# Keeping the last GLA head's gated output on chip for the first output projection

A Trainium2 kernel in raw Bass, reviewed for correctness before it was run.

## The reference

~~~python
import math
import jax, jax.numpy as jnp
from jax import lax
import numpy as np
D_MODEL = 1024
BATCH = 1
SEQ = 1024
DEPTH = 2
DEC_BATCH = 8
DEC_SEQ = 4
PAST_LEN = 512
PAGE_SIZE = 128
N_A = DEPTH // 2
N_B = DEPTH - N_A
H_A = 4
DK_A = D_MODEL // 2 // H_A
DV_A = D_MODEL // H_A
KA = H_A * DK_A
VA = H_A * DV_A
GATE_RANK = 16
GATE_NORMALIZER = 16.0
GLA_CHUNK = 64
IN_A = 2 * KA + 2 * VA + GATE_RANK
H_B = 8
DQK_B = D_MODEL // (2 * H_B)
DV_B = 2 * DQK_B
QB = H_B * 2 * DQK_B
ZB = H_B * DV_B
Q_BLOCK = 128
EPS = 1e-6
kernel_name = "yoco_gla_diffattn_step"
def rms_norm(x, g):
    x32 = x.astype(jnp.float32)
    y = x32 * lax.rsqrt(jnp.mean(x32 * x32, axis=-1, keepdims=True) + EPS)
    return (y * g.astype(jnp.float32)).astype(x.dtype)
def ada_mod(x, c, g, w_ada, b_ada, n):
    mod = jax.nn.silu(c) @ w_ada + b_ada
    parts = [p[:, None, :] for p in jnp.split(mod, n, axis=-1)]
    h = rms_norm(x, g) * (1.0 + parts[1]) + parts[0]
    return h, parts[2:]
def gla_recurrence(q, k, v, logg, s0):
    b_, t_ = q.shape[:2]
    c_ = math.gcd(t_, GLA_CHUNK)
    n_ = t_ // c_
    def to_chunks(a):
        return a.reshape(b_, n_, c_, *a.shape[2:]).swapaxes(0, 1)
    causal = jnp.tril(jnp.ones((c_, c_), bool))[None, :, :, None, None]
    def step(s, inp):
        qc, kc, vc, gc = inp
        cum = jnp.cumsum(gc, axis=1)
        o_inter = jnp.einsum('bthk,bhkv->bthv', qc * jnp.exp(cum), s)
        rel = jnp.where(causal, cum[:, :, None] - cum[:, None, :], -jnp.inf)
        attn = jnp.einsum('bthk,bshk,btshk->bhts', qc, kc, jnp.exp(rel))
        o_intra = jnp.einsum('bhts,bshv->bthv', attn, vc)
        last = cum[:, -1]
        s_new = jnp.exp(last)[..., None] * s + jnp.einsum(
            'bshk,bshv->bhkv', kc * jnp.exp(last[:, None] - cum), vc)
        return s_new, o_inter + o_intra
    s_fin, o = lax.scan(step, s0, (to_chunks(q), to_chunks(k), to_chunks(v), to_chunks(logg)))
    return o.swapaxes(0, 1).reshape(b_, t_, H_A, DV_A), s_fin
def gla_block(x, c, s0, norm_g, ada_w, ada_b, w_in, w_g2, b_g, onorm_g, w_out):
    f32 = jnp.float32
    h, (gate,) = ada_mod(x, c, norm_g, ada_w, ada_b, 3)
    b_, t_, _ = h.shape
    q, k, v, z, glow = jnp.split(h @ w_in, [KA, 2 * KA, 2 * KA + VA, 2 * KA + 2 * VA], axis=-1)
    q = q.reshape(b_, t_, H_A, DK_A).astype(f32) * (DK_A ** -0.5)
    k = k.reshape(b_, t_, H_A, DK_A).astype(f32)
    v = v.reshape(b_, t_, H_A, DV_A).astype(f32)
    logg = (jax.nn.log_sigmoid((glow @ w_g2 + b_g).astype(f32)) / GATE_NORMALIZER).reshape(b_, t_, H_A, DK_A)
    o, s_fin = gla_recurrence(q, k, v, logg, s0.astype(f32))
    o = rms_norm(o, onorm_g).reshape(b_, t_, VA).astype(x.dtype)
    out = (o * jax.nn.silu(z)) @ w_out
    return x + gate * out, s_fin.astype(s0.dtype)
def shared_kv(x, c, g_kv, ada_w_kv, ada_b_kv, w_k, w_v, g_k):
    h, _ = ada_mod(x, c, g_kv, ada_w_kv, ada_b_kv, 2)
    b_, t_, _ = h.shape
    k = rms_norm((h @ w_k).reshape(b_, t_, H_B, 2, DQK_B), g_k)
    v = (h @ w_v).reshape(b_, t_, H_B, DV_B)
    return k, v
def diff_scores(q, k, q_pos, k_pos):
    s = jnp.einsum('bqhcd,bkhcd->bhcqk', q, k, preferred_element_type=jnp.float32) * (DQK_B ** -0.5)
    slopes = 2.0 ** (-8.0 * jnp.arange(1, H_B + 1, dtype=jnp.float32) / H_B)
    dist = (q_pos[:, None] - k_pos[None, :]).astype(jnp.float32)
    s = s - (slopes[:, None, None] * dist)[None, :, None]
    return jnp.where(k_pos[None, :] <= q_pos[:, None], s, -jnp.inf)
def diff_weights(s, lam):
    p = jax.nn.softmax(s, axis=-1)
    return p[:, :, 0] - lam * p[:, :, 1]
def diff_attn_prompt(q, k, v, lam):
    b_, t_ = q.shape[:2]
    nb = t_ // Q_BLOCK
    k_pos = jnp.arange(t_)
    v32 = v.astype(jnp.float32)
    qb = q.reshape(b_, nb, Q_BLOCK, H_B, 2, DQK_B).swapaxes(0, 1)
    def block(args):
        qi, i = args
        q_pos = i * Q_BLOCK + jnp.arange(Q_BLOCK)
        w = diff_weights(diff_scores(qi, k, q_pos, k_pos), lam)
        return jnp.einsum('bhqk,bkhe->bqhe', w, v32)
    o = lax.map(block, (qb, jnp.arange(nb)))
    return o.swapaxes(0, 1).reshape(b_, t_, H_B, DV_B)
def diff_attn_sample(q, k_new, v_new, k_past, v_past, lam):
    t_ = q.shape[1]
    past = k_past.shape[1]
    q_pos = past + jnp.arange(t_)
    s = jnp.concatenate([diff_scores(q, k_past, q_pos, jnp.arange(past)),
                         diff_scores(q, k_new, q_pos, q_pos)], axis=-1)
    w = diff_weights(s, lam)
    return (jnp.einsum('bhqk,bkhe->bqhe', w[..., :past], v_past.astype(jnp.float32))
            + jnp.einsum('bhqk,bkhe->bqhe', w[..., past:], v_new.astype(jnp.float32)))
def diff_block(x, c, attend, lam, lam_init, norm_g, ada_w, ada_b, w_in, g_q, g_sub, w_out):
    h, (gate,) = ada_mod(x, c, norm_g, ada_w, ada_b, 3)
    b_, t_, _ = h.shape
    q, z = jnp.split(h @ w_in, [QB], axis=-1)
    q = rms_norm(q.reshape(b_, t_, H_B, 2, DQK_B), g_q)
    o = attend(q, lam)
    o = rms_norm(o, g_sub) * (1.0 - lam_init)
    out = (o.reshape(b_, t_, ZB).astype(x.dtype) * jax.nn.silu(z)) @ w_out
    return x + gate * out
def setup_inputs(seed: int = 0) -> dict:
    key = jax.random.key(seed)
    keys = iter(jax.random.split(key, 48))
    f32 = jnp.float32
    def nrm(shape, scale):
        return jax.random.normal(next(keys), shape, f32) * scale
    def gain(shape):
        return 1.0 + nrm(shape, 0.02)
    D = D_MODEL
    n_pages = PAST_LEN // PAGE_SIZE
    n_pool = (DEC_BATCH * n_pages * 5 + 3) // 4
    perm = jax.random.permutation(next(keys), n_pool)[: DEC_BATCH * n_pages]
    page_table = perm.reshape(DEC_BATCH, n_pages).astype(jnp.int32)
    return {
        "x_prompt": nrm((BATCH, SEQ, D), 1.0),
        "x_sample": nrm((DEC_BATCH, DEC_SEQ, D), 1.0),
        "c_prompt": nrm((BATCH, D), 1.0),
        "c_sample": nrm((DEC_BATCH, D), 1.0),
        "state_gla": nrm((N_A, DEC_BATCH, H_A, DK_A, DV_A), 1.0),
        "cache_k": nrm((n_pool, PAGE_SIZE, H_B, 2, DQK_B), 1.0),
        "cache_v": nrm((n_pool, PAGE_SIZE, H_B, DV_B), 1.0),
        "page_table": page_table,
        "norm_a": gain((N_A, D)),
        "ada_w_a": nrm((N_A, D, 3 * D), 0.5 * D ** -0.5),
        "ada_b_a": nrm((N_A, 3 * D), 0.01),
        "w_in_a": nrm((N_A, D, IN_A), D ** -0.5),
        "w_g2_a": nrm((N_A, GATE_RANK, KA), GATE_RANK ** -0.5),
        "b_g_a": nrm((N_A, KA), 0.1),
        "onorm_a": gain((N_A, DV_A)),
        "w_out_a": nrm((N_A, VA, D), VA ** -0.5),
        "norm_kv": gain((D,)),
        "ada_w_kv": nrm((D, 2 * D), 0.5 * D ** -0.5),
        "ada_b_kv": nrm((2 * D,), 0.01),
        "w_k": nrm((D, QB), D ** -0.5),
        "w_v": nrm((D, ZB), D ** -0.5),
        "g_k": gain((DQK_B,)),
        "norm_b": gain((N_B, D)),
        "ada_w_b": nrm((N_B, D, 3 * D), 0.5 * D ** -0.5),
        "ada_b_b": nrm((N_B, 3 * D), 0.01),
        "w_in_b": nrm((N_B, D, QB + ZB), D ** -0.5),
        "g_q": gain((N_B, DQK_B)),
        "lambda_q1": nrm((N_B, DQK_B), 0.1),
        "lambda_k1": nrm((N_B, DQK_B), 0.1),
        "lambda_q2": nrm((N_B, DQK_B), 0.1),
        "lambda_k2": nrm((N_B, DQK_B), 0.1),
        "subln_b": gain((N_B, DV_B)),
        "w_out_b": nrm((N_B, ZB, D), ZB ** -0.5),
    }
def reference(x_prompt, x_sample, c_prompt, c_sample, state_gla, cache_k, cache_v, page_table,
              norm_a, ada_w_a, ada_b_a, w_in_a, w_g2_a, b_g_a, onorm_a, w_out_a,
              norm_kv, ada_w_kv, ada_b_kv, w_k, w_v, g_k,
              norm_b, ada_w_b, ada_b_b, w_in_b, g_q, lambda_q1, lambda_k1, lambda_q2, lambda_k2,
              subln_b, w_out_b):
    f32 = jnp.float32
    yp, ys = x_prompt, x_sample
    s0_prompt = jnp.zeros((x_prompt.shape[0], H_A, DK_A, DV_A), state_gla.dtype)
    gla_p, gla_s = [], []
    for l in range(N_A):
        prm = (norm_a[l], ada_w_a[l], ada_b_a[l], w_in_a[l], w_g2_a[l], b_g_a[l], onorm_a[l], w_out_a[l])
        yp, sp = gla_block(yp, c_prompt, s0_prompt, *prm)
        ys, ss = gla_block(ys, c_sample, state_gla[l], *prm)
        gla_p.append(sp)
        gla_s.append(ss)
    kp, vp = shared_kv(yp, c_prompt, norm_kv, ada_w_kv, ada_b_kv, w_k, w_v, g_k)
    ks, vs = shared_kv(ys, c_sample, norm_kv, ada_w_kv, ada_b_kv, w_k, w_v, g_k)
    nb_, n_pages = page_table.shape
    past = n_pages * PAGE_SIZE
    k_past = cache_k[page_table].reshape(nb_, past, H_B, 2, DQK_B)
    v_past = cache_v[page_table].reshape(nb_, past, H_B, DV_B)
    for j in range(N_B):
        lam_init = 0.8 - 0.6 * math.exp(-0.3 * (N_A + j))
        lam = (jnp.exp(jnp.sum(lambda_q1[j].astype(f32) * lambda_k1[j].astype(f32)))
               - jnp.exp(jnp.sum(lambda_q2[j].astype(f32) * lambda_k2[j].astype(f32))) + lam_init)
        prm = (norm_b[j], ada_w_b[j], ada_b_b[j], w_in_b[j], g_q[j], subln_b[j], w_out_b[j])
        yp = diff_block(yp, c_prompt, lambda q, lm: diff_attn_prompt(q, kp, vp, lm), lam, lam_init, *prm)
        ys = diff_block(ys, c_sample, lambda q, lm: diff_attn_sample(q, ks, vs, k_past, v_past, lm),
                        lam, lam_init, *prm)
    return (yp, ys, jnp.stack(gla_p), jnp.stack(gla_s), kp, vp, ks, vs)
_drawn_inputs = setup_inputs
def setup_inputs(seed=0):
    import zlib
    import numpy as np
    out = dict(_drawn_inputs(seed))
    spreads = {}
    factors = {'onorm_a': 8.0,
     'norm_kv': 2.987,
     'ada_b_kv': 4.321,
     'g_k': 3.582,
     'norm_b': 8.0,
     'ada_b_b': 8.0,
     'g_q': 8.0,
     'lambda_q1': 2.689,
     'lambda_k1': 3.353,
     'lambda_q2': 3.958,
     'lambda_k2': 200.0,
     'subln_b': 63.335}
    for name, (base, spread) in spreads.items():
        noise = np.random.default_rng([zlib.crc32(name.encode()), seed]).standard_normal(out[name].shape)
        drawn = base * np.exp(spread * noise) if base else spread * noise
        out[name] = __import__('jax').numpy.asarray(drawn.astype(out[name].dtype))
    for name, factor in factors.items():
        out[name] = (out[name] * factor).astype(out[name].dtype)
    return out
~~~

## The kernel before

This version passed the check below.

Parts that the change does not touch are left out, as marked.

~~~python
from contextlib import ExitStack
import numpy as np
import concourse.bass as bass
from concourse import mybir
F32 = mybir.dt.float32
F32R = mybir.dt.float32r
I32 = mybir.dt.int32
ALU = mybir.AluOpType
ACT = mybir.ActivationFunctionType
AX = mybir.AxisListType
P = 128
D = 1024
KC = D // P
TP = 1024
NT = TP // P
SB, SL = 8, 4
TS = SB * SL
T = TP + TS
NC = SB + 1
THIRD = T // 3
HA, DK, DV = 4, 128, 256
RANK = 16
HB, DQ, DE = 8, 64, 128
PAST, PAGE = 512, 128
NPG = PAST // PAGE
EPS = 1e-6
LEVELS = [64, 32, 16, 8, 4, 2, 1]
NL = len(LEVELS)
SLEV = [5, 6]
SR = 2 * TS
NEG = -1.0e30
V_ADA, V_NORM_A, V_NORM_KV, V_NORM_B, V_BG, V_ONORM, V_SUBLN, V_GQ, V_GK, V_N = 0, 64, 72, 80, 88, 92, 94, 95, 96, 97
M_A, M_KV, M_B, M_N = 0, 24, 40, 64
def apart(eng, passed):
    eng.sem_inc(passed, 1)
def thirds(ap):
    return [ap[:, THIRD * j:THIRD * (j + 1)] for j in range(3)]
def bcast(ap, *shape):
    return ap.broadcast_to(list(shape))
def build(nc, A, OUT, SCR):
    g = ExitStack()
    with g:
        def sb(name, shape, ctx=g, dt=F32):
            return ctx.enter_context(nc.sbuf_tensor(name, shape, dt))
        def sem(name, ctx=g):
            return ctx.enter_context(nc.semaphore(name))
# ... lines 47 to 51 left out
        K = {"sem": shared}
# ... lines 53 to 69 left out
        with ExitStack() as c:
# ... lines 71 to 73 left out
            ps = c.enter_context(nc.psum_tensor("no_ps", [P, 4, 512], F32))
# ... lines 75 to 79 left out
class Norm:
# ... lines 81 to 85 left out
    def act_square(self, eng, k):
        if k >= 3:
            eng.wait_ge(self.sq_used, self.use * (KC - 1) + k - 2)
        self.nc.scalar.activation(self.acc[:] if k == 0 else self.sq[:, k % 2, :], self.src[:, k, :], ACT.Square).then_inc(self.sq_ready, 1)
    def dve_add(self, eng, k, slot, first=False):
        eng.wait_ge(self.sq_ready, k + (self.use * KC + 1))
# ... lines 92 to 118 left out
    def dve_samples(self, eng, tmp):
# ... lines 120 to 126 left out
        for n, (dst, a, b) in enumerate(self.affine):
            bv = bcast(mod[:, b:b + KC, 1:NC].unsqueeze(3), P, KC, SB, SL)
            self.nc.vector.tensor_tensor(dst[:, :, TP:T].rearrange("p k (b t) -> p k b t", b=SB), tmp[:, n], bv, ALU.add).then_inc(self.s_mul, 1)
def setup(nc, A, SCR, K):
    with ExitStack() as c:
        sem = lambda n: K["sem"]("su_" + n)
        tile = lambda n, s: c.enter_context(nc.sbuf_tensor("su_" + n, s, F32))
        psT = c.enter_context(nc.psum_tensor("su_psT", [P, 2, 512], F32))
        psM = c.enter_context(nc.psum_tensor("su_psM", [P, 2, 512], F32))
        psS = c.enter_context(nc.psum_tensor("su_psS", [P, 4, 512], F32))
# ... lines 137 to 144 left out
        XB = 3
# ... lines 146 to 165 left out
        GROUPS = 3
        TABS = 20
# ... lines 168 to 175 left out
        with nc.Block() as block:
            @block.sync
            def _(sp):
                sp.dma_start(ident[:], A["ident"]).then_inc(s_id, 16)
                sp.dma_start(ones[:], A["ones"]).then_inc(s_tab, 16)
                sp.sem_inc(s_wfree, 4)
# ... lines 182 to 204 left out
            def _(pe):
                pe.wait_ge(s_id, 16)
                for t in range(NT + 1):
# ... lines 208 to 217 left out
                    if t == 2:
                        pe.wait_ge(s_tab, 16 * TABS)
                        nc.tensor.transpose(psM[:, 0, 0:V_N], rows[:], ident[0:V_N, 0:V_N]).then_inc(s_vecT, 1)
                        pe.wait_ge(s_csil, 1)
                        for k in range(KC):
# ... lines 223 to 273 left out
            def _(dve):
# ... lines 275 to 322 left out
                norm.dve_samples(dve, tmp)
                def low(k):
                    if k == 0:
                        dve.wait_ge(norm.s_mul, 4)
                    dve.wait_ge(s_hi, k + 1)
                    nc.vector.tensor_tensor(K["Hl"][:, k, :], xT[:, k, :], K["Hh"][:, k, :], ALU.subtract).then_inc(s_lo, 1)
                for k in range(KC - 2):
# ... lines 330 to 333 left out
def gla(nc, A, OUT, SCR, K):
    MODS, MS = 10, 2
    with ExitStack() as c:
        sem = lambda n: K["sem"]("gl_" + n)
        tile = lambda n, s: c.enter_context(nc.sbuf_tensor("gl_" + n, s, F32))
        psP = c.enter_context(nc.psum_tensor("gl_psP", [P, 2, 512], F32))
        psL = c.enter_context(nc.psum_tensor("gl_psL", [P, 4, 512], F32))
        psO = c.enter_context(nc.psum_tensor("gl_psO", [P, 512], F32))
        psK = c.enter_context(nc.psum_tensor("gl_psK", [P, 512], F32))
        part = lambda n, s: c.enter_context(nc.sbuf_tensor("gl_" + n, s, F32R))
        raw, wh, wl = [K["w0"], K["w1"]], part("w_high", [P, 2, KC, P]), part("w_low", [P, 2, KC, P])
        wlow, lowh, lowl = K["wlow"], part("wlow_high", [P, KC, RANK]), part("wlow_low", [P, KC, RANK])
        Q_TILE, K_TILE, Z_TILE, V_TILE, TILES = 0, 1, 2, 4, 6
        SPLITS = KC + 1
# ... lines 348 to 369 left out
        X = K["B2"]
# ... lines 371 to 390 left out
                                                   sem("o_normed"), sem("o_gated"))
        s_wm = [sem(f"w_mod_in{b}") for b in range(MS)]
        wkv, wb = A["ada_w_kv"].rearrange("(k p) n -> p k n", p=P), A["ada_w_b"].rearrange("(k p) n -> p k n", p=P)
        def mod_tile(i, n):
            return i * 4 + (M_KV + n) if n < 4 else i * 6 + (M_B + n - 4)
        win = A["w_in_a"].rearrange("(k p) n -> p k n", p=P)
        CH = NT + 1
        V_UNITS = {(0, 2): 17, (2, 4): 18, (4, 5): 19, (5, 6): 20, (6, 7): 22, (7, 8): 24, (8, 9): 26}
        M_UNITS = [15, 16, 21, 23, 25, 27, 28, 29, 30, 31]
        M_CHUNK = [[], [2], [3], [4], [5], [6], [7], [], [8, 9]]
        UNITS = 32
        lvl = lambda ap, L: ap.rearrange("p (n a l) -> p n a l", a=2, l=L)
        def over_heads(eng, head):
            with eng.Fori(0, HA - 1) as i:
                head(i, False)
            head(HA - 1, True)
        with nc.Block() as block:
            @block.sync
            def _(sp):
                for dst, name in ((masks, "masks"), (smasks, "smasks"), (restart, "restart"), (rowsel, "rowsel")):
                    sp.dma_start(dst[:], A[name]).then_inc(s_const, 16)
                with sp.Fori(0, HA) as i:
                    sp.dma_start(sst[:], A["state_gla"][:, bass.ds(i, 1), :, :].rearrange("b h k v -> k (b h) v")).then_inc(s_sin, 16)
                    sp.wait_ge(s_st, 8 * i + 8)
                    sp.dma_start(OUT["state_p"][bass.ds(i, 1), :, :].rearrange("h k v -> k (h v)"), state[:, (NT - 1) % 2, :]).then_inc(s_pout, 16)
                    sp.wait_ge(s_sst, 8 * i + 8)
                    sp.dma_start(OUT["state_s"][:, bass.ds(i, 1), :, :].rearrange("b h k v -> k (b h) v"), sst[:]).then_inc(s_sout, 16)
                    sp.wait_ge(s_sout, 16 * (i + 1))
                    sp.wait_ge(s_g2, 2 * i + 4)
                    apart(sp, passed["sp"])
                    sp.dma_start(SCR["G"].rearrange("(k p) t -> p k t", p=P)[:, bass.ds(2 * i, 2), :], Gs).then_inc(s_pout, 16)
                for b in range(2):
                    sp.wait_ge(s_lo, SPLITS + TILES * HA)
                    sp.dma_start(K[f"w{b}"][:], A["w_out_a"].rearrange("(k p) n -> p k n", p=P)[:, :, b * P:(b + 1) * P]).then_inc(
                        K["sem"](f"op_w_in{b}"), 16)
                sp.wait_ge(s_pout, 32 * HA)
            @block.gpsimd
            def _(pool):
                nc.gpsimd.memset(one[:], 1.0).then_inc(s_set, 1)
                def load(i, n):
                    pool.wait_ge(s_lo, TILES * i + (SPLITS + n - 1))
                    apart(pool, passed["pool"])
                    first, step = ((0, P), (512, P), (2048, DV), (2048 + P, DV), (1024, DV), (1024 + P, DV))[n]
                    pool.dma_start(raw[n % 2][:], win[:, :, bass.ds(i * step + first, P)]).then_inc(s_w[n % 2], 16)
                def load_g2(i):
                    pool.wait_ge(s_proj, i * UNITS + 9)
                    apart(pool, passed["pool"])
                    pool.dma_start(wg2[:], A["w_g2_a"][:, bass.ds(i * DK, DK)]).then_inc(s_g2in, 16)
                def head(i, last):
                    for n in range(Z_TILE, TILES):
                        load(i, n)
                    for n in range(MODS):
                        pool.wait_ge(s_proj, i * UNITS + (UNITS + M_UNITS[n - MS] if n >= MS else M_UNITS[n - MS]) + 1)
                        apart(pool, passed["pool"])
                        src = wkv[:, :, bass.ds(i * 4 * P + n * P, P)] if n < 4 else wb[:, :, bass.ds(i * 6 * P + (n - 4) * P, P)]
                        pool.dma_start(wm[:, n % MS], src).then_inc(s_wm[n % MS], 16)
                        if n == 3 and not last:
# ... lines 448 to 450 left out
                load_g2(0)
                over_heads(pool, head)
            @block.tensor
            def _(pe):
# ... lines 455 to 459 left out
                H, W = (Hh, Hl), (wh, wl)
# ... lines 461 to 471 left out
                def project(i, unit, n):
                    mm = products(psP[:, bank(i, unit), 0:THIRD], lambda a, k: W[a][:, n % 2, k, :], lambda b, k: thirds(H[b][:, k, :])[unit % 3])
                    mm.then_inc(s_proj, 1)
                def head(i, last):
                    def project_v(lo, hi):
                        b = bank(i, V_UNITS[(lo, hi)])
# ... lines 478 to 529 left out
                    for j in range(3):
                        b = bank(i, 6 + j)
                        nc.tensor.matmul(psP[:, b, 0:THIRD], wg2[:], thirds(low[:])[j], start=True, stop=True).then_inc(s_proj, 1)
                    for u in range(6):
                        if u % 3 == 0:
# ... lines 535 to 597 left out
            def _(act):
                A_ = nc.scalar.activation
                def high(i, n, unit):
                    act.wait_ge(s_w[n % 2], i * 48 + 16 * (n // 2 + 1))
                    if unit is not None:
                        act.wait_ge(s_proj, (i + 1) * UNITS + (unit + 1))
                        apart(act, passed["act"])
                    A_(wh[:, n % 2], raw[n % 2][:], ACT.Copy).then_inc(s_hi, 1)
                act.wait_ge(s_low_in, 16)
                A_(lowh[:], wlow[:], ACT.Copy).then_inc(s_hi, 1)
                high(0, Q_TILE, None)
                high(0, K_TILE, None)
                act.wait_ge(s_lowps, 1)
                A_(low[:].rearrange("p (j t) -> p j t", j=3), psL[0:RANK, 0:3, 0:THIRD], ACT.Copy).then_inc(s_low, 1)
                act.wait_ge(s_set, 2)
                act.sem_inc(s_pfree, 2)
# ... lines 614 to 617 left out
                def copy_q(i, unit):
                    A_(thirds(qT[:])[unit], psP[:, done(i, unit), 0:THIRD], ACT.Copy, scale=DK ** -0.5).then_inc(s_pfree, 1)
                def head(i, last):
                    def copy_v(lo, hi):
                        b = done(i, V_UNITS[(lo, hi)])
                        n = P if lo < NT else TS
                        A_(v[0:n, lo:hi, :].rearrange("p a d -> p (a d)"), psP[0:n, b, 0:(hi - lo) * DV], ACT.Copy).then_inc(s_v, 1)
                        act.wait_ge(s_v, 7 * i + list(V_UNITS).index((lo, hi)) + 1)
                        act.sem_inc(s_pfree, 1)
# ... lines 627 to 631 left out
                    def copy_keys(r):
                        act.wait_ge(s_kps, 3 * i + r + 1)
                        if r < 2:
                            A_(khT[:, 4 * r:4 * r + 4, :].rearrange("p a d -> p (a d)"), psK[:], ACT.Copy).then_inc(s_kT, 1)
                        else:
                            A_(khT[0:TS, NT, :], psK[0:TS, 0:P], ACT.Copy).then_inc(s_kT, 1)
                    high(i, Z_TILE, 2)
                    for j in range(3):
                        A_(thirds(kT[:])[j], psP[:, done(i, 3 + j), 0:THIRD], ACT.Copy).then_inc(s_pfree, 1)
                    high(i, Z_TILE + 1, 5)
                    for j in range(3):
                        b = done(i, 6 + j)
                        apart(act, passed["act"])
                        A_(thirds(gk[:])[j], psP[:, b, 0:THIRD], ACT.Identity, bias=vec[:, bass.ds(i + V_BG, 1)])
                        A_(thirds(ec[:])[j], psP[:, b, 0:THIRD], ACT.Abs, bias=vec[:, bass.ds(i + V_BG, 1)]).then_inc(s_pfree, 1)
                    act.wait_ge(s_pfree, i * UNITS + 2 + 9)
                    A_(ec[:], ec[:], ACT.Exp, scale=-1.0).then_inc(s_ge, 1)
# ... lines 649 to 676 left out
                    for t in range(CH):
# ... lines 678 to 681 left out
                        apart(act, passed["act"])
                        A_(Gs[:, :, t * P:t * P + n], psO[:, 0:2 * n].rearrange("p (a t) -> p a t", a=2), ACT.Copy).then_inc(s_oev, 1)
                        for m in M_CHUNK[t]:
                            modulation(m)
# ... lines 686 to 705 left out
            def _(dve):
                V = nc.vector
                def low_part(i, n):
                    dve.wait_ge(s_hi, TILES * i + (SPLITS + n + 1))
                    V.tensor_tensor(wl[:, n % 2], raw[n % 2][:], wh[:, n % 2], ALU.subtract).then_inc(s_lo, 1)
                dve.wait_ge(s_hi, SPLITS)
                V.tensor_tensor(lowl[:], wlow[:], lowh[:], ALU.subtract).then_inc(s_lo, 1)
                low_part(0, Q_TILE)
# ... lines 714 to 716 left out
                def head(i, final):
# ... lines 718 to 729 left out
                    def zgate(u):
                        dve.wait_ge(s_pfree, i * UNITS + 2 + 9 + u + 1)
                        dst = thirds(zs[:, u // 3, :])[u % 3]
                        V.scalar_tensor_tensor(dst, th[:, u % 2, :], 1.0, dst, ALU.add, ALU.mult).then_inc(s_zs, 1)
                    for L, size in enumerate(LEVELS):
                        parts = [(0, TP)] + ([(TP, T)] if L in SLEV else [])
# ... lines 736 to 765 left out
                    for t in range(NT):
# ... lines 767 to 776 left out
                        if t == 0:
                            V.tensor_copy(state[:, 0, :], psK[:, 0:DV]).then_inc(s_st, 1)
                        else:
                            dve.wait_ge(s_o, CH * i + t)
                            dve.wait_ge(s_st, 8 * i + t)
                            V.scalar_tensor_tensor(state[:, t % 2, :], state[:, (t - 1) % 2, :], dec[:, t:t + 1], psK[:, 0:DV], ALU.mult, ALU.add).then_inc(s_st, 1)
                        if t == 5 and not final:
                            low_part(i + 1, Q_TILE)
                    dve.wait_ge(s_lv, CH * i + CH)
                    dve.wait_ge(s_A, CH * i + NT)
                    V.tensor_tensor(tmp[0:TS, 0:3, 0:TS], psL[0:TS, 0, 0:3 * TS].rearrange("p (l t) -> p l t", l=3), smasks[:], ALU.mult).then_inc(s_lm, 1)
                    dve.wait_ge(s_lm, CH * i + CH)
                    V.tensor_reduce(As[:], tmp[0:TS, 0:3, 0:TS].rearrange("p l t -> p t l"), AX.X, ALU.add).then_inc(s_A, 1)
                    dve.wait_ge(s_kT, 3 * i + 3)
                    dve.wait_ge(s_A, CH * (i + 1))
                    V.tensor_tensor(khm, bcast(khT[0:TS, NT, :].unsqueeze(1), TS, SB, P), bcast(rowsel[:].unsqueeze(2), TS, SB, P), ALU.mult).then_inc(s_khm, 1)
                    dve.wait_ge(s_ups, i + 1)
                    for b in range(SB):
                        V.scalar_tensor_tensor(sst[:, b, :], sst[:, b, :], dec[:, NT + b:NT + b + 1], psL[:, b // 2, (b % 2) * DV:(b % 2 + 1) * DV],
                                               ALU.mult, ALU.add).then_inc(s_sst, 1)
                    if not final:
                        low_part(i + 1, K_TILE)
                    dve.wait_ge(s_ors, i + 2)
                    for half in range(2):
                        o = Gs[:, half, :]
                        V.scalar_tensor_tensor(o, o, vec[:, V_ONORM + half:V_ONORM + half + 1], ors, ALU.mult, ALU.mult).then_inc(s_g1, 1)
                        dve.wait_ge(s_g1, 2 * i + half + 1)
                        dve.wait_ge(s_zs, 6 * i + 6)
                        V.tensor_tensor(o, o, zs[:, half, :], ALU.mult).then_inc(s_g2, 1)
                    dve.wait_ge(s_pout, 32 * (i + 1))
                    dve.wait_ge(s_g2, 2 * (i + 1) + 2)
                over_heads(dve, head)
def out_proj(nc, W, resid, keep, dst, gate, K, use, norm=None, Gin=None, OUT=None):
    with ExitStack() as c:
        sem = lambda n: K["sem"]("op_" + n)
        ps = c.enter_context(nc.psum_tensor(f"op{use}_ps", [P, 2, 512], F32))
        w = [K["w0"], K["w1"]]
        part = lambda n, s: c.enter_context(nc.sbuf_tensor(f"op{use}_{n}", s, F32R))
        wh, wl = part("w_high", [P, 2, KC, P]), part("w_low", [P, 2, KC, P])
        Gh, Gl = part("G_high", [P, KC, T]), part("G_low", [P, KC, T])
        x = K[("B1", "B2")[use]][:, 0:2, :]
        sg = c.enter_context(nc.sbuf_tensor(f"op{use}_sg", [P, 2, TS], F32))
        s_w = [sem(f"w_in{b}") for b in range(2)]
        s_x = [sem(f"x_in{b}") for b in range(2)]
        s_mm, s_free, s_sg, s_out, s_kept = sem("summed"), sem("added"), sem("sample_gated"), sem("tile_ready"), sem("kept")
        s_hi, s_lo, s_gin = sem("high_ready"), sem("low_ready"), sem("G_in")
        G, mod, ident = K["G"], K["mod"], K["ident"]
        if OUT is not None:
            psY = c.enter_context(nc.psum_tensor("op_psY", [P, 3, 512], F32))
            ys = c.enter_context(nc.sbuf_tensor("op_ys", [P, 2, NT + 1, P], F32))
            s_turned, s_y, s_yout = sem("y_turned"), sem("y_copied"), [sem(f"y_out{b}") for b in range(2)]
        GROUPS = [(r, min(r + 4, NT + 1)) for r in range(0, NT + 1, 4)]
        base = use * (3 * KC + KC)
        third_split = lambda j: base + (1 + KC, 2 + 2 * KC, 2 + 3 * KC)[j]
        tile_split = lambda m: m + (base + 2 + 3 * KC - 1)
        def splits(weights, third):
            weights(0)
            for j in range(3):
                for k in range(KC):
                    third(j, k)
                if j == 0:
                    weights(1)
        wd = W.rearrange("(k p) n -> p k n", p=P)
        with nc.Block() as block:
            @block.sync
            def _(sp):
                if use == 0:
                    sp.dma_start(G[:, :, 0:THIRD], Gin[:, :, 0:THIRD]).then_inc(s_kept, 16)
                    sp.dma_start(G[:, :, THIRD:T], Gin[:, :, THIRD:T]).then_inc(s_gin, 16)
                    sp.sem_inc(s_out, 2)
                for b in range(2):
                    sp.wait_ge(s_out, use * KC + b + 1)
                    sp.dma_start(x[:, b], resid[b * P:(b + 1) * P, :]).then_inc(s_x[b], 16)
                def load(i, split):
                    for b in range(2):
                        sp.wait_ge(s_lo, split(b))
                        sp.dma_start(w[b][:], wd[:, :, bass.ds(i * 2 * P + b * P, P)]).then_inc(s_w[b], 16)
                        sp.wait_ge(s_out, i * 2 + (use * KC + b + 1))
                        sp.dma_start(x[:, b], resid[bass.ds(i * 2 * P + b * P, P), :]).then_inc(s_x[b], 16)
                load(1, lambda b: base + (1, 2 + KC)[b])
                with sp.Fori(2, KC // 2) as i:
                    load(i, lambda b: tile_split(i * 2 + (b - 2)))
                if keep is not None:
                    with sp.Fori(0, KC) as m:
                        sp.wait_ge(s_out, m + 3)
                        sp.dma_start(keep[bass.ds(m * P, P), :], dst[:, bass.ds(m, 1), :].rearrange("p a t -> p (a t)")).then_inc(s_kept, 16)
                    sp.wait_ge(s_kept, 16 * KC + 16)
            @block.tensor
            def _(pe):
                def turn(m, slot, first=False):
                    pe.wait_ge(s_out, m + (use * KC + 3))
                    for r, (lo, hi) in enumerate(GROUPS):
# ... lines 869 to 871 left out
                        for t in range(lo, hi):
                            n = P if t < NT else TS
                            mm = nc.tensor.transpose(psY[0:n, r, (t - lo) * P:(t - lo + 1) * P], dst[:, slot, t * P:t * P + n], ident[:])
                        mm.then_inc(s_turned, 1)
                def tiles(i, first):
                    s = i + use * KC // 2
                    for b in range(2):
                        if first:
                            pe.wait_ge(s_lo, base + (1, 2 + KC)[b])
                        else:
                            pe.wait_ge(s_lo, tile_split(i * 2 + b))
                        for j in range(3):
                            u = 3 * b + j
                            pe.wait_ge(s_free, s * 6 + u + 1)
                            for k in range(KC):
                                if first and b == 0:
                                    pe.wait_ge(s_lo, third_split(j) - KC + k + 1)
                                for n, (ws, gs) in enumerate(((wh, Gh), (wh, Gl), (wl, Gh))):
                                    mm = nc.tensor.matmul(ps[:, u % 2, 0:THIRD], ws[:, b, k, :], thirds(gs[:, k, :])[j],
                                                          start=(k == 0 and n == 0), stop=(k == KC - 1 and n == 2))
                            mm.then_inc(s_mm, 1)
                        if OUT is not None and not (first and b == 0):
                            turn(i * 2 + (b - 1), 1 - b, first)
                tiles(0, True)
                with pe.Fori(1, KC // 2) as i:
                    tiles(i, False)
                if norm is not None:
                    norm.pe_sum(pe)
                if OUT is not None:
                    turn(KC - 1, 1)
            @block.scalar
            def _(act):
                def weights(m):
                    act.wait_ge(s_w[m % 2], 16 * ((use * KC + m) // 2 + 1))
                    if m >= 2:
                        act.wait_ge(s_mm, 3 * (use * KC + m - 1))
                    nc.scalar.activation(wh[:, m % 2], w[m % 2][:], ACT.Copy).then_inc(s_hi, 1)
                def third(j, k):
                    if Gin is not None and k == 0 and j < 2:
                        act.wait_ge((s_kept, s_gin)[j], 16)
                    nc.scalar.activation(thirds(Gh[:, k, :])[j], thirds(G[:, k, :])[j], ACT.Copy).then_inc(s_hi, 1)
                splits(weights, third)
                def store(m):
                    if m >= 2:
                        act.wait_ge(s_yout[m % 2], 32 * (m // 2))
                    for r, (lo, hi) in enumerate(GROUPS):
                        act.wait_ge(s_turned, 3 * m + r + 1)
                        n = P if lo < NT else TS
                        nc.scalar.activation(ys[0:n, m % 2, lo:hi, :].rearrange("p t d -> p (t d)"), psY[0:n, r, 0:(hi - lo) * P],
                                             ACT.Copy).then_inc(s_y, 1)
                    act.wait_ge(s_y, 3 * m + 3)
                    cols = slice(m * P, (m + 1) * P)
                    act.dma_start(OUT["y_p"][:, cols].rearrange("(t p) d -> p t d", p=P), ys[:, m % 2, 0:NT, :]).then_inc(s_yout[m % 2], 16)
                    act.dma_start(OUT["y_s"][:, cols], ys[0:TS, m % 2, NT, :]).then_inc(s_yout[m % 2], 16)
                for m in range(KC):
                    if m + 2 < KC:
                        weights(m + 2)
                    if OUT is not None and m:
                        store(m - 1)
                    if norm is not None:
                        act.wait_ge(s_out, use * KC + 2 + m + 1)
                        norm.act_square(act, m)
                if norm is not None:
                    norm.act_rstd(act)
                if OUT is not None:
                    store(KC - 1)
                    for b in range(2):
                        act.wait_ge(s_yout[b], 16 * KC)
            @block.vector
            def _(dve):
                V = nc.vector
                if use == 0:
                    dve.sem_inc(s_free, 2)
                done = [base]
                def low(dst, src, high):
                    done[0] += 1
                    dve.wait_ge(s_hi, done[0])
                    V.tensor_tensor(dst, src, high, ALU.subtract).then_inc(s_lo, 1)
                splits(lambda m: low(wl[:, m], w[m][:], wh[:, m]),
                       lambda j, k: low(thirds(Gl[:, k, :])[j], thirds(G[:, k, :])[j], thirds(Gh[:, k, :])[j]))
                def tiles(i, first, last):
                    s = i + use * KC // 2
                    for b in range(2):
                        if norm is not None and not first:
                            norm.dve_add(dve, i * 2 + b - 1, 1 - b)
                        dve.wait_ge(s_x[b], 16 * (s + 1))
                        gp = mod[:, bass.ds(i * 2 + b + gate, 1), 0:1].rearrange("p a c -> p (a c)")
                        gs = mod[:, bass.ds(i * 2 + b + gate, 1), 1:NC].rearrange("p a c -> p (a c)")
                        if OUT is None:
                            d = dst[:, bass.ds(i * 2 + b, 1), :].rearrange("p a t -> p (a t)")
                        else:
                            d = dst[:, b, :]
                            if not first:
                                dve.wait_ge(s_turned, i * 6 + (3 * b - 3))
                        for j in range(3):
                            u = 3 * b + j
                            dve.wait_ge(s_mm, s * 6 + u + 1)
                            n = THIRD if j < 2 else THIRD - TS
                            lo = THIRD * j
                            if j == 2:
                                V.tensor_tensor(sg[:, b, :].rearrange("p (s t) -> p s t", s=SB),
# ... lines 973 to 977 left out
                        if not last:
                            dve.wait_ge(s_hi, tile_split(i * 2 + (b + 2)))
                            V.tensor_tensor(wl[:, b], w[b][:], wh[:, b], ALU.subtract).then_inc(s_lo, 1)
                tiles(0, True, False)
                with dve.Fori(1, KC // 2 - 1) as i:
                    tiles(i, False, False)
                tiles(KC // 2 - 1, False, True)
# ... lines 985 to 1006 left out
def attention(nc, A, OUT, K, norm):
    with ExitStack() as c:
        sem = lambda n: K["sem"]("at_" + n)
        tile = lambda n, s, dt=F32: c.enter_context(nc.sbuf_tensor("at_" + n, s, dt))
        psP = c.enter_context(nc.psum_tensor("at_psP", [P, 2, 512], F32))
        psS = c.enter_context(nc.psum_tensor("at_psS", [P, 4, 512], F32))
        psW = c.enter_context(nc.psum_tensor("at_psW", [P, 512], F32))
        psO = c.enter_context(nc.psum_tensor("at_psO", [P, 512], F32))
# ... lines 1015 to 1026 left out
        S = tile("S", [P, 2, 2, TP])
# ... lines 1028 to 1031 left out
        SS = S[0:SR, 0, 1, 0:PAST + TS]
        nmx, rsum, rr = tile("nmx", [P, 2, 2]), tile("rsum", [P, 2, 2]), tile("rr", [P, 2, 2])
        QZ, QN = tile("QZ", [P, SB * (SR + SL)]), tile("QN", [P, SR])
# ... lines 1035 to 1057 left out
        UNITS = 12
        GROUPS = [(r, min(r + 4, NT + 1)) for r in range(0, NT + 1, 4)]
        WG = [(i + 4) // 4 for i in range(NT)]
        WB = [sum(WG[:i]) for i in range(NT + 1)]
        wd = {"q": A["w_in_b"].rearrange("(k p) n -> p k n", p=P)[:, :, 0:D], "z": A["w_in_b"].rearrange("(k p) n -> p k n", p=P)[:, :, D:2 * D],
              "k": A["w_k"].rearrange("(k p) n -> p k n", p=P), "v": A["w_v"].rearrange("(k p) n -> p k n", p=P)}
        def over_heads(eng, head):
            with eng.Fori(0, HB - 1) as i:
                head(i, False)
            head(HB - 1, True)
        with nc.Block() as block:
            @block.sync
            def _(sp):
                for dst, name in ((bias, "bias"), (sbias, "sbias"), (bones, "bones"), (comb, "comb"), (rowsel, "lamsel")):
                    sp.dma_start(dst[:], A[name]).then_inc(s_const, 16)
                sp.dma_start(pt[:], A["page_table"].rearrange("b n -> (b n)").unsqueeze(0)).then_inc(s_pt, 16)
                sp.wait_ge(s_pt, 16)
# ... lines 1075 to 1094 left out
            def _(pool):
# ... lines 1096 to 1100 left out
                def load_weights(name, i, used):
                    pool.wait_ge(s_proj, i * UNITS + used)
                    apart(pool, passed["pool"])
                    pool.dma_start(w[name][:], wd[name][:, :, bass.ds(i * P, P)]).then_inc(s_w[name], 16)
                def head(i, last):
                    load_weights("z", i, 9)
                    load_weights("v", i, UNITS + 3)
# ... lines 1108 to 1117 left out
            def _(pe):
# ... lines 1119 to 1125 left out
                def project_v(r, i):
# ... lines 1127 to 1133 left out
                    mm.then_inc(s_proj, 1)
                def head(i, last):
                    def squares(r):
                        pe.wait_ge(s_sq, 2 * i + r + 1)
# ... lines 1138 to 1256 left out
            def _(act):
                A_ = nc.scalar.activation
# ... lines 1259 to 1261 left out
                def done(i, unit):
                    act.wait_ge(s_proj, (i + 1) * UNITS + unit + 1)
                    return unit % 2
                def copy_out(dst, i, unit):
                    b = done(i, unit)
                    A_(thirds(dst[:])[unit % 3], psP[:, b, 0:THIRD], ACT.Copy).then_inc(s_qk, 1)
                    act.wait_ge(s_qk, 6 * i + (unit if unit < 6 else unit - UNITS + 6) + 1)
                    act.sem_inc(s_pfree, 1)
                def head(i, last):
                    def rstd(r):
                        act.wait_ge(s_oss, 3 * i + r + 1)
# ... lines 1273 to 1292 left out
                    for r, (lo, hi) in enumerate(GROUPS):
                        b = done(i, 9 + r)
                        n = P if lo < NT else TS
                        A_(v[0:n, lo:hi, :].rearrange("p a d -> p (a d)"), psP[0:n, b, 0:(hi - lo) * P], ACT.Copy).then_inc(s_v, 1)
                        act.wait_ge(s_v, 3 * i + r + 1)
                        act.sem_inc(s_pfree, 1)
                        act.wait_ge(s_kops, 3 * i + r + 1)
                        A_(ko[0:n, lo:hi, :].rearrange("p a d -> p (a d)"), psW[0:n, 0:(hi - lo) * P], ACT.Copy).then_inc(s_ko, 1)
                    def exps(t):
                        n = P * (t + 1)
# ... lines 1303 to 1306 left out
                    def copies(t):
                        for r in range(WG[t]):
                            lo, hi = 4 * r, min(4 * r + 4, t + 1)
                            act.wait_ge(s_wps, WB[NT] * i + WB[t] + r + 1)
                            if t >= 2:
                                act.wait_ge(s_pv, NT * i + t - 1)
                            A_(wT[:, t % 2, lo * P:hi * P], psW[:, 0:(hi - lo) * P], ACT.Copy).then_inc(s_wT, 1)
                    def out(t):
                        act.wait_ge(s_pv, NT * i + t + 1)
                        apart(act, passed["act"])
                        A_(G[:, bass.ds(i, 1), t * P:(t + 1) * P].rearrange("p a t -> p (a t)"), psO[:, (t % 2) * P:(t % 2 + 1) * P], ACT.Copy).then_inc(s_oev, 1)
                    exps(0)
                    def cached(b):
                        act.wait_ge(s_kcps, SB * i + SB + b + 1)
                        if b >= 2:
                            act.wait_ge(s_ssc, (SB + 1) * i + b - 1)
                        A_(kcT[:, b % 2, :], psP[:, 0, :], ACT.Copy).then_inc(s_kcT, 1)
                    for t in range(NT):
                        if t == 1:
# ... lines 1326 to 1341 left out
                    act.wait_ge(s_wsps, i + 1)
                    A_(wsT[:, 0:NPG, :].rearrange("p a d -> p (a d)"), psW[:, 0:NPG * TS], ACT.Copy).then_inc(s_wsT, 1)
                    A_(wsT[0:TS, NPG, :], psW[0:TS, NPG * TS:(NPG + 1) * TS], ACT.Copy).then_inc(s_wsT, 1)
                    if not last:
                        copy_out(qT, i, UNITS + 1)
                    g = G[:, bass.ds(i, 1), :].rearrange("p a t -> p (a t)")
                    act.wait_ge(s_spv, i + 2)
                    apart(act, passed["act"])
                    A_(g[:, TP:T], psO[:, 0:TS], ACT.Copy).then_inc(s_soev, 1)
                    act.wait_ge(s_soev, i + 1)
                    act.wait_ge(s_oev, NT * (i + 1))
# ... lines 1353 to 1365 left out
            def _(dve):
                V = nc.vector
# ... lines 1368 to 1374 left out
                with dve.Fori(0, HB) as i:
                    V.tensor_scalar(bias[:], bias[:], 0.5, None, ALU.mult).then_inc(s_bias, 1)
                    V.tensor_scalar(sbias[:], sbias[:], 0.5, None, ALU.mult).then_inc(s_bias, 1)
                    def norm(r, dst, col):
                        dve.wait_ge(s_rs, 2 * i + r + 1)
                        V.scalar_tensor_tensor(dst[:], dst[:], vec[:, col:col + 1], rs[:], ALU.mult, ALU.mult).then_inc(s_qn, 1)
                    dve.wait_ge(s_sq, 2 * i + 1)
                    norm(0, qT, V_GQ)
# ... lines 1383 to 1467 left out
_OUTS = {"y_p": (TP, D), "y_s": (TS, D), "state_p": (HA, DK, DV), "state_s": (SB, HA, DK, DV), "k_p": (TP, HB, P), "v_p": (TP, HB, DE),
         "k_s": (TS, HB, P), "v_s": (TS, HB, DE)}
def kernel(**inputs):
# ... lines 1471 to 1486 left out
    for name, x in flat.items():
        arrays["in_" + name] = np.ascontiguousarray(x)
        ins[name] = nc.dram_tensor("in_" + name, x.shape, mybir.dt.from_np(x.dtype), kind="ExternalInput").ap()
    outs = {name: nc.dram_tensor("out_" + name, shape, F32, kind="ExternalOutput").ap() for name, shape in _OUTS.items()}
    scratch = {name: nc.dram_tensor("scr_" + name, (D, T), F32, kind="Internal").ap() for name in ("xT", "x1T", "G")}
# ... lines 1492 to 1498 left out
~~~

## The change

The gated output of GLA heads 0 to 2 still goes through the DRAM scratch `G`. The last head's output stays in its SBUF buffer, which removes one store and a quarter of the reload between the two stages. The first output projection reads its last two input chunks straight from that buffer, which is also its destination, and overwrites it only after the high and low parts have been split off. The semaphore totals and the sync engine's head loop are adjusted for the missing store.

~~~diff
--- before.py
+++ after.py
@@ -408,23 +408,26 @@
             @block.sync
             def _(sp):
                 for dst, name in ((masks, "masks"), (smasks, "smasks"), (restart, "restart"), (rowsel, "rowsel")):
                     sp.dma_start(dst[:], A[name]).then_inc(s_const, 16)
-                with sp.Fori(0, HA) as i:
+                def head(i, last):
                     sp.dma_start(sst[:], A["state_gla"][:, bass.ds(i, 1), :, :].rearrange("b h k v -> k (b h) v")).then_inc(s_sin, 16)
                     sp.wait_ge(s_st, 8 * i + 8)
                     sp.dma_start(OUT["state_p"][bass.ds(i, 1), :, :].rearrange("h k v -> k (h v)"), state[:, (NT - 1) % 2, :]).then_inc(s_pout, 16)
                     sp.wait_ge(s_sst, 8 * i + 8)
                     sp.dma_start(OUT["state_s"][:, bass.ds(i, 1), :, :].rearrange("b h k v -> k (b h) v"), sst[:]).then_inc(s_sout, 16)
                     sp.wait_ge(s_sout, 16 * (i + 1))
+                    if last:
+                        return
                     sp.wait_ge(s_g2, 2 * i + 4)
                     apart(sp, passed["sp"])
                     sp.dma_start(SCR["G"].rearrange("(k p) t -> p k t", p=P)[:, bass.ds(2 * i, 2), :], Gs).then_inc(s_pout, 16)
+                over_heads(sp, head)
                 for b in range(2):
                     sp.wait_ge(s_lo, SPLITS + TILES * HA)
                     sp.dma_start(K[f"w{b}"][:], A["w_out_a"].rearrange("(k p) n -> p k n", p=P)[:, :, b * P:(b + 1) * P]).then_inc(
                         K["sem"](f"op_w_in{b}"), 16)
-                sp.wait_ge(s_pout, 32 * HA)
+                sp.wait_ge(s_pout, 32 * HA - 16)
             @block.gpsimd
             def _(pool):
                 nc.gpsimd.memset(one[:], 1.0).then_inc(s_set, 1)
                 def load(i, n):
@@ -802,9 +805,9 @@
                         V.scalar_tensor_tensor(o, o, vec[:, V_ONORM + half:V_ONORM + half + 1], ors, ALU.mult, ALU.mult).then_inc(s_g1, 1)
                         dve.wait_ge(s_g1, 2 * i + half + 1)
                         dve.wait_ge(s_zs, 6 * i + 6)
                         V.tensor_tensor(o, o, zs[:, half, :], ALU.mult).then_inc(s_g2, 1)
-                    dve.wait_ge(s_pout, 32 * (i + 1))
+                    dve.wait_ge(s_pout, 32 * (i + 1) - (16 if final else 0))
                     dve.wait_ge(s_g2, 2 * (i + 1) + 2)
                 over_heads(dve, head)
 def out_proj(nc, W, resid, keep, dst, gate, K, use, norm=None, Gin=None, OUT=None):
     with ExitStack() as c:
@@ -818,10 +821,12 @@
         sg = c.enter_context(nc.sbuf_tensor(f"op{use}_sg", [P, 2, TS], F32))
         s_w = [sem(f"w_in{b}") for b in range(2)]
         s_x = [sem(f"x_in{b}") for b in range(2)]
         s_mm, s_free, s_sg, s_out, s_kept = sem("summed"), sem("added"), sem("sample_gated"), sem("tile_ready"), sem("kept")
+        G, mod, ident = K["G"], K["mod"], K["ident"]
+        LEFT = KC if Gin is None else KC - 2
+        source = lambda k: G[:, k, :] if k < LEFT else dst[:, k - LEFT, :]
         s_hi, s_lo, s_gin = sem("high_ready"), sem("low_ready"), sem("G_in")
-        G, mod, ident = K["G"], K["mod"], K["ident"]
         if OUT is not None:
             psY = c.enter_context(nc.psum_tensor("op_psY", [P, 3, 512], F32))
             ys = c.enter_context(nc.sbuf_tensor("op_ys", [P, 2, NT + 1, P], F32))
             s_turned, s_y, s_yout = sem("y_turned"), sem("y_copied"), [sem(f"y_out{b}") for b in range(2)]
@@ -840,10 +845,10 @@
         with nc.Block() as block:
             @block.sync
             def _(sp):
                 if use == 0:
-                    sp.dma_start(G[:, :, 0:THIRD], Gin[:, :, 0:THIRD]).then_inc(s_kept, 16)
-                    sp.dma_start(G[:, :, THIRD:T], Gin[:, :, THIRD:T]).then_inc(s_gin, 16)
+                    sp.dma_start(G[:, 0:LEFT, 0:THIRD], Gin[:, 0:LEFT, 0:THIRD]).then_inc(s_kept, 16)
+                    sp.dma_start(G[:, 0:LEFT, THIRD:T], Gin[:, 0:LEFT, THIRD:T]).then_inc(s_gin, 16)
                     sp.sem_inc(s_out, 2)
                 for b in range(2):
                     sp.wait_ge(s_out, use * KC + b + 1)
                     sp.dma_start(x[:, b], resid[b * P:(b + 1) * P, :]).then_inc(s_x[b], 16)
@@ -908,9 +913,9 @@
                     nc.scalar.activation(wh[:, m % 2], w[m % 2][:], ACT.Copy).then_inc(s_hi, 1)
                 def third(j, k):
                     if Gin is not None and k == 0 and j < 2:
                         act.wait_ge((s_kept, s_gin)[j], 16)
-                    nc.scalar.activation(thirds(Gh[:, k, :])[j], thirds(G[:, k, :])[j], ACT.Copy).then_inc(s_hi, 1)
+                    nc.scalar.activation(thirds(Gh[:, k, :])[j], thirds(source(k))[j], ACT.Copy).then_inc(s_hi, 1)
                 splits(weights, third)
                 def store(m):
                     if m >= 2:
                         act.wait_ge(s_yout[m % 2], 32 * (m // 2))
@@ -947,9 +952,9 @@
                     done[0] += 1
                     dve.wait_ge(s_hi, done[0])
                     V.tensor_tensor(dst, src, high, ALU.subtract).then_inc(s_lo, 1)
                 splits(lambda m: low(wl[:, m], w[m][:], wh[:, m]),
-                       lambda j, k: low(thirds(Gl[:, k, :])[j], thirds(G[:, k, :])[j], thirds(Gh[:, k, :])[j]))
+                       lambda j, k: low(thirds(Gl[:, k, :])[j], thirds(source(k))[j], thirds(Gh[:, k, :])[j]))
                 def tiles(i, first, last):
                     s = i + use * KC // 2
                     for b in range(2):
                         if norm is not None and not first:
~~~

## The check

The check is the build for the chip, then a run in the instruction-level simulator with its race detector on. The run must end, and the outputs must be finite and agree with the reference within bounds. The ways it can end:

A. it passes
B. a data race: two accesses to the same memory (SBUF, PSUM or DRAM) that nothing orders, a PSUM bank conflict among them
C. a semaphore race: a wait that different increments can meet, or an increment or clear that is not ordered with a wait and can change what the wait sees
D. deadlock or hang: instructions wait on each other for ever, whether the build finds the cycle, the simulator stops, or the run times out
E. NaN or inf turns up in an output or on the way
F. wrong values: finite, but they differ from the reference by more than the check allows
G. a read of memory that was never written or still holds another tile's data, or an access out of bounds
H. the build refuses the kernel: no space, an operand or instruction that the hardware rules do not allow, or a check of the builder such as low-precision accumulation
I. the chip stops the program with an error

## The review, before the run

**Reuse of the buffer (highest risk).** `source(k)` gives `dst[:, 0, :]` and `dst[:, 1, :]` for k = 6, 7. The vector engine later writes those same rows as output tiles 0 and 1.
- ScalarE reads them in `third(j, k)` and increments `s_hi`. Every vector `low` first does `dve.wait_ge(s_hi, done[0])`, so after the last `low` all ScalarE reads are over.
- The vector reads come first in program order, since `splits(...)` stands before `tiles(0, True, False)`.
- A semaphore chain closes it as well. The write of third j of tile 0 waits on `s_mm` for u = j. That matmul group waits on `s_lo` up to `third_split(j)`, which counts the lows of that third for all eight k. Tile 1 is later still.
- The residual `x` lands in `B1[:, 0:2]` for use 0, so it cannot overwrite a source held in `B2`.

**Hand-over between stages.** The sync engine no longer waits for the last `s_g2`. The vector engine still ends its head with `dve.wait_ge(s_g2, 2 * (i + 1) + 2)`, which is 10 for i = 3, so both gated halves have landed before it leaves the block. ScalarE's first read in the projection then relies on the join at the end of `nc.Block()`. The kernel already leans on that join: `masks` is written at the start of `gla` with no wait, in space that `setup` released.

**Location of `Gs` (least trust).** The definitions of `Gs` and of the `dst` passed in are not shown. The change is right only if `Gs` is `X[:, 0:2, :]` with `X = K["B2"]`, and `dst` is `B2`. The visible code agrees: `Gs` is used without `[:]`, like a view; it has shape [P, 2, T]; and `B1` is taken by `x`. A different offset would give wrong values or a read of unwritten memory.

**`s_pout`.** Heads 0 to 2 add 32 each, which is 96. The last head adds 16 for `state_p`, so the total is 112.
- The sync engine waits for `32 * HA - 16` = 112.
- The vector engine waits for 32, 64, 96 and then 128 - 16 = 112.
- Each wait is for the full sum issued so far. `state_p` of head i+1 needs `s_st` from a vector engine that already passed 32(i+1), so no later increment can fill an earlier wait. No wait stays out of reach.

**Weight prefetch.** The loads of `w0` and `w1` now issue without the last `s_g2` wait before them. They still wait for `s_lo` at SPLITS + TILES * HA = 9 + 24 = 33, the final count. Each `low_part` waits on `s_hi`, so both readers of `raw` are finished.

**DRAM scratch.** Rows for k = 0..5 are stored by heads 0 to 2 and waited for through `s_pout` before the reload. The reload is cut to `0:LEFT` with LEFT = 6 on both sides. Rows for k = 6, 7 are neither written nor read. `G[:, 6:8]` is not read in use 0, because both split users go through `source`.

**Counts in the projection.** `s_kept` and `s_gin` still get 16 each from the reload. The closing wait of 16 * KC + 16 is unchanged. The number and order of splits are the same, so `third_split` and `tile_split` hold.

**Coverage and layout.** ScalarE writes `Gs` for all nine chunks, including the 32 sample columns. THIRD = 352 and 3 * 352 = 1056 = T. Head 3 maps to chunks 6 and 7, halves 0 and 1.

**Loop form.** `over_heads(sp, head)` runs trips 0 to 2 in `Fori` and then calls `head(3, True)` with a Python integer. GpSimd and ScalarE already use `bass.ds` that way. The early `return` skips the `Gs` store, with the `s_g2` wait and the `apart` call before it.

**Second projection.** `Gin` is None there, as the existing guard in `third` implies, so LEFT = KC and nothing changes.

**Numerics.** The same fp32 values are split and no arithmetic changes.

Chances: A 0.81, B 0.06, C 0.02, D 0.02, E 0.01, F 0.04, G 0.02, H 0.015, I 0.005.

Forecast: A.

## The result

The version passed the check.

## Which parts matter

Each of these was run through the same check:

- the change without its part at lines 426 to 426 (from `sp.wait_ge(s_pout, 32 * HA)`) of the kernel before: deadlocked ("DeadlockException: Deadlock detected! / simulate(): machine quiescent with 5 timeline(s) still parked — deadlock: /   core 0 I-3978: parked on SemWait { wait: SyncWait { sync_type: semaphore, id: 148, ant_name: Some("gl_pstate_out"), wait_mode: sem_ge_imm, wait_value: Some(128), wait_reg: None }, receive_overhead_ns: 0 }")
- the change without its part at lines 844 to 845 (from `sp.dma_start(G[:, :, 0:THIRD], Gin[:, :, 0:THIRD]).then_inc(s_kept, 16`) of the kernel before: produced NaN or inf ("NonfiniteError: scr_G has 90112 nan elements, 25%")

## Why

**The last head's buffer as source and destination.** In the first projection `source(k)` gives `dst[:, 0, :]` for k = 6 and `dst[:, 1, :]` for k = 7. The same rows become output tiles 0 and 1.

ScalarE reads a third, then increments `s_hi`. The matching vector `low` waits with `dve.wait_ge(s_hi, done[0])`. All the lows stand before `tiles(0, True, False)` in the vector engine's program, so ScalarE's reads are finished, and the vector engine's own reads are issued, before the first output write.

A second chain agrees. The matmuls of tile 0 wait up to `third_split(j)`, which is `base` + 9, 18 and 26. Those are the counts after weights 0 plus third 0, then weights 1 plus third 1, then third 2. The vector engine writes only after `s_mm`. Moving an output tile ahead of the splits should hang, because its `s_mm` wait needs matmuls that wait for those lows; without the `s_mm` wait it could overwrite a source (neither was run).

**Hand-over between the blocks.** Before the change, ScalarE's reads of all eight chunks followed the reload, through `act.wait_ge((s_kept, s_gin)[j], 16)`. For k = 6 and 7 that wait no longer covers the data. What remains is the vector engine's `dve.wait_ge(s_g2, 2 * (i + 1) + 2)`, which is 10 in the last head, followed by the end of `nc.Block()`. The pass with the race detector on supports this order.

**The store total.** Heads 0 to 2 add 32 each to `s_pout`, and the last head adds 16. The total is 96 + 16 = 112.

The vector engine waits for 32, 64, 96 and 112. The sync engine's closing wait is `32 * HA - 16`, also 112. That wait stands after every increment of `s_pout`, all of which the sync engine itself issues.

The run without this part shows what the old number does. An instruction stayed parked on `gl_pstate_out` with a wait value of 128. That is `32 * HA`, and nothing is left to supply the last 16. Leaving the vector engine's wait at `32 * (i + 1)` should hang in the same way (not run).

**The reload.** The scratch rows of chunks 6 and 7 are no longer written, so both loads are cut to `0:LEFT` with LEFT = 6.

The run without this part stopped with "scr_G has 90112 nan elements, 25%". The count fits the first load exactly: 128 partitions × 2 chunks × 352 columns = 90112, a quarter of 128 × 8 × 352. No split reads `G[:, 6:8]` in this use, so those values would have been loaded and never used. The run was refused all the same.

**The early weight loads.** The two `w_out_a` loads lose the last `s_g2` wait before them. They keep `sp.wait_ge(s_lo, SPLITS + TILES * HA)`, which is 33. Each low part first waits on the matching `s_hi`, so both readers of the raw buffers are done.

**Not settled.** The definition of `Gs` and the `dst` argument are not printed. Correct outputs are strong evidence that they name the same rows. No run isolates the hand-over, the vector engine's new wait, or the two changes to `source(k)`.

## On a chip

No chip run is shown. The hand-over of the last head's rows now rests on the vector engine's `s_g2` wait and the end of the block instead of on a DMA wait, which rests on the code alone. The Trainium skill's "DMA: Bandwidth & Descriptors" warns that DMAs in flight on one semaphore can fill each other's waits; the waits on `s_pout` ask for the full sum issued so far, so that hazard looks closed by the code.

## The review in hindsight

The forecast was right. Two steps decided it: the count of `s_pout` to 112, with both closing waits changed to match, and the order of the lows before `tiles(0, True, False)`, together with the semaphore chain from `s_lo` through the matmuls to `s_mm`. The first is confirmed, for the sync engine's wait, by the run that kept 128 and hung. The review also saw that scratch rows for k = 6 and 7 are "neither written nor read", and the run with the wide reload shows that the narrowing of the loads was required.

One step was weaker than it reads. For the join at the end of the block, the review argued from `masks` being written "in space that `setup` released". The printed code shows neither where that buffer lies nor which memory it reuses, so this was an inference. The passing run is better support for the join than that argument.

## What to carry to other kernels

When a store is taken out of a loop's last trip, recount its semaphore over all trips and correct every wait on the total, on every engine. In the run above, one closing wait left at the old total hung the kernel.

Cut the matching load as well, even where its extra rows are never used: the simulator refused a load that covered rows no longer written. When a buffer becomes both source and destination, show for each part of it that every reader of that part, on every engine, is finished before the first write to that part.
